# A change to a kernel

A Trainium2 kernel in Tile. Each change is traced through the code before it is run; then its result is given, and at the end why.

## The inputs

From the reference program:

~~~python
D_MODEL = 1024
BATCH = 1
SEQ = 1024
DEPTH = 1
CTX_LEN = 256
GRID_W = 64
CHUNK = 128
ROWS_PER_CHUNK = CHUNK // GRID_W
MIX_W = D_MODEL
S5_W = D_MODEL // 4
GM_W = MIX_W - S5_W
GM_HEAD_DIM = 128
GM_HEADS = GM_W // GM_HEAD_DIM
S5_GROUP = 16
S5_GROUPS = S5_W // S5_GROUP
S5_STATE = 64
IN_COLS = S5_W + 2 * GM_W
N_EXPERTS = 16
CAPACITY_FACTOR = 2
D_FF = 2816
ALPHA = (2.0 * DEPTH) ** 0.25
BETA = (8.0 * DEPTH) ** -0.25
LN_EPS = 1e-6
kernel_name = 'hybrid_gmlp_s5_ecmoe_prefix_dit_block'
_first_inputs = setup_inputs
_narrow_inputs = setup_inputs
~~~

The reference program's inputs, by name, type and shape:

~~~text
x: float32 [1, 1024, 1024]
c: float32 [1, 1024]
ctx: float32 [1, 256, 1024]
c_ctx: float32 [1024]
w_ada: float32 [1, 1024, 6144]
b_ada: float32 [1, 6144]
w_in: float32 [1, 1024, 1792]
gm_ws: float32 [1, 6, 128, 128]
gm_bs: float32 [1, 6, 128]
s5_a_re: float32 [1, 2, 16, 64]
s5_a_im: float32 [1, 2, 16, 64]
s5_log_step: float32 [1, 2, 16]
s5_b_re: float32 [1, 2, 16, 64, 16]
s5_b_im: float32 [1, 2, 16, 64, 16]
s5_c_re: float32 [1, 2, 16, 16, 64]
s5_c_im: float32 [1, 2, 16, 16, 64]
s5_d: float32 [1, 16, 16]
s5_w_glu: float32 [1, 256, 256]
s5_b_glu: float32 [1, 256]
w_out: float32 [1, 1024, 1024]
ln1_g: float32 [1, 1024]
ln1_b: float32 [1, 1024]
w_router: float32 [1, 1024, 16]
moe_w_gate: float32 [1, 16, 1024, 2816]
moe_w_up: float32 [1, 16, 1024, 2816]
moe_w_down: float32 [1, 16, 2816, 1024]
ln2_g: float32 [1, 1024]
ln2_b: float32 [1, 1024]
~~~

## The kernel

This version passes the check below. Parts that the changes do not touch are left out, as marked.

~~~python
import collections
import itertools
import math
from contextlib import ExitStack
import concourse.bass as bass
import concourse.tile as tile
from concourse import mybir
from concourse._compat import with_exitstack
F32 = mybir.dt.float32
F32R = mybir.dt.float32r
BF = mybir.dt.bfloat16
I32 = mybir.dt.int32
AF = mybir.ActivationFunctionType
OP = mybir.AluOpType
PSUM = bass.MemoryType.PSUM
D = 1024
SEQ = 1024
NT = SEQ // 128
E = 16
DFF = 2816
ALPHA = 2.0 ** 0.25
LN_EPS = 1e-6
MAGIC = 12582912.0
PI = math.pi
PPE = 33
PULL0 = 9
PULL1 = 1
PULL2 = 4.5
AHEAD = 3
NH = 4
NR = 1
FREE = 0, 4, 0, 2, 0, 0, 1, 1
FREE2 = 1
LASTMM = (0, 0), (0, 1), (1, 0), (1, 1), (2, 0), (3, 0), (2, 1), (3, 1)
STEPS = 3
WAIT = 20
LATE = 494, 509, 513, 517, 521, 523
FINAL = 508, 510, 512, 514, 516, 518, 520, 522, 525, 526
SPREAD = 28
WHOLE = 0, 2, 4, 6, 10, 12, 16, 18, 514, 517, 520, 523, 525, 526, 527
SMALL = [("ident", 128), ("combo", 130), ("before", 128), ("cc", 16), ("b_ada", 48), ("gm_bs", 6), ("b_glu", 2),
         ("w_router", 128), ("dcol", 8), ("id2", 16), ("tidx", 8), ("pidx", 1), ("slots", 128)]
LAG = 1, 2, 3, 4
HOLD = 0
EARLY = 2
HDVE = (1,)
MDVE = ()
START = "a0 a1 a2 a3 a4 a5 x0 a6 a7 w0 x1 x2 p w1".split()
PULLA = 2
CARRY = 0.0
HSACT = 1, 1, 1, 1, 1, 1, 1, 1
HMACT = 1, 1, 1, 1, 1, 1, 1, 1
ADAT = 0, 4
WO3 = 0
WODVE = 0, 1, 2, 3
UDRAIN = 4
GPOOL = 1
PULLS = 2
W8 = 6
W9 = 8
N1 = 0
XB = 3
def bc(ap, shape):
    return ap.to_broadcast(shape)
class S5:
    def __init__(self, nc, pool, psum, psum_tr, ident, id2, dcol):
        self.nc, self.ps, self.ptr = nc, psum, psum_tr
        self.ident, self.id2, self.dcol = ident, id2, dcol
        self.half = [pool, pool]
    def more(self, pool):
        self.half[1] = pool
    def t(self, name, *shape, tag=None, q=0):
        return self.half[q % 2].tile([128, *shape], F32, name=name, tag=tag or name)
    def exp(self, out, x, w):
        nc, v = self.nc, self.nc.vector
        xc, n, r, p = w[:, 0], w[:, 1], w[:, 2], w[:, 3]
        v.tensor_scalar(xc, x, -88.0, 88.3, op0=OP.max, op1=OP.min)
        v.tensor_scalar(n, xc, 1.4426950408889634, MAGIC, op0=OP.mult, op1=OP.add)
        v.tensor_scalar(n, n, -MAGIC, None, op0=OP.add)
        v.scalar_tensor_tensor(r, n, -0.693359375, xc, op0=OP.mult, op1=OP.add)
        v.scalar_tensor_tensor(r, n, 2.12194440e-4, r, op0=OP.mult, op1=OP.add)
        v.tensor_scalar(p, r, 1.0 / 5040, None, op0=OP.mult)
# ... lines 83 to 87 left out
    def cmul(self, o, a, b, t, v):
        v.tensor_tensor(t[0], a[0], b[0], OP.mult)
        v.tensor_tensor(t[1], a[1], b[1], OP.mult)
        v.tensor_tensor(t[2], a[0], b[1], OP.mult)
        v.tensor_tensor(t[3], a[1], b[0], OP.mult)
        v.tensor_tensor(o[0], t[0], t[1], OP.subtract)
        v.tensor_tensor(o[1], t[2], t[3], OP.add)
    def powers(self, out, base, n, t, sq, v):
# ... lines 96 to 100 left out
        while k < n:
            nxt = (sq[0][:, :, i:i + 1], sq[1][:, :, i:i + 1])
            self.cmul(nxt, cur, cur, [x[:, :, 0:1] for x in t], v)
            m = min(k, n - k)
            self.cmul([o[:, :, k:k + m] for o in out], [o[:, :, 0:m] for o in out],
                      [bc(x, [128, 16, m]) for x in nxt], [x[:, :, 0:m] for x in t], v)
            cur, k, i = nxt, k + m, i + 1
            yield
        return cur
    def flip(self, out, src, n, order, v):
        for c in range(2):
            o = out[c].rearrange("p (q d r) k -> p q d r k", q=4, d=2)
            s = src[c].rearrange("p (q d r) k -> p q d r k", q=4, d=2)
            for d in range(2):
                x = s[:, :, d, :, 0:n]
                v.tensor_copy(o[:, :, d], x if order[d] > 0 else x[:, :, :, ::-1])
    def load(self, src):
        self.par = self.t("par", 4, 160, tag="z0").rearrange("p a b -> p (a b)")
        self.nc.sync.dma_start(self.par[:, 0:560], src[:, 0:560])
    def load_c(self, src):
        self.pc = self.t("pc", 2, 256).rearrange("p a b -> p (a b)")
        self.nc.sync.dma_start(self.pc, src[:, 560:1072])
# ... lines 123 to 127 left out
        def parts(o, n, b):
            return [scr[:, o + 16 * b * i:o + 16 * b * (i + 1)].rearrange("p (a b) -> p a b", b=b) for i in range(n)]
# ... lines 130 to 228 left out
    def tmps(self, *shape):
        n = math.prod(shape)
        x = [self.t(f"tmp{i}", 320)[:, 0:n] for i in range(2)]
        if len(shape) == 3:
            return [y.rearrange("p (a b c) -> p a b c", a=shape[0], b=shape[1]) for y in x]
        return [y.rearrange("p (a b) -> p a b", a=shape[0]) for y in x]
# ... lines 235 to 248 left out
    def lift_b(self, q):
        c = slice(4 * q, 4 * q + 4)
        sh = [128, 4, 8, 16]
        self.bl = [self.t(f"bl{i}", 4, 8, 16, tag=f"bp{i}", q=q) for i in range(2)]
        yield from self.cmul2(self.bl, [bc(x[:, c, :, None], sh) for x in self.pb],
                              [bc(x[:, c, None, :], sh) for x in self.bb])
        for i in range(2):
            for gp in range(2):
                rows = slice(64 * gp, 64 * gp + 64)
                self.nc.vector.tensor_scalar(self.bz[i][rows, :, 16 * gp:16 * gp + 16], self.bb[i][rows, c],
                                             -1.0 if i else 1.0, None, op0=OP.mult)
    def turn_b(self):
        blT = [self.t(f"blT{i}", 4, 128) for i in range(2)]
        for i in range(2):
            ps = self.ptr()
            for k in range(4):
                self.nc.tensor.transpose(ps[:, k * 128:(k + 1) * 128], self.bl[i][:, k].rearrange("p j h -> p (j h)"),
                                         self.ident)
            self.nc.scalar.activation(blT[i].rearrange("p c x -> p (c x)"), ps, AF.Copy)
        return blT
    def lift_c(self, q):
        c = slice(4 * q, 4 * q + 4)
        sh = [128, 4, 9, 16]
        cri = [self.pc[:, 256 * i:256 * i + 256].rearrange("p (c h) -> p c h", h=16) for i in range(2)]
        self.cx = [self.t(f"cx{i}", 4, 9, 16, q=q) for i in range(2)]
        yield from self.cmul2(self.cx, [bc(x[:, c, :, None], sh) for x in self.pa],
                              [bc(x[:, c, None, :], sh) for x in cri])
    def phasors(self, q):
        c = slice(4 * q, 4 * q + 4)
        sh = [128, 4, 10, 16]
        e = [self.t(f"e{i}", 4, 160, q=q) for i in range(2)]
        yield from self.cmul2([x.rearrange("p c (a b) -> p c a b", a=10) for x in e],
                   [bc(x[:, c, :, None], sh) for x in self.ea], [bc(x[:, c, None, :], sh) for x in self.eb])
        return e
# ... lines 283 to 361 left out
    def read(self, q, u, mm, P, T, cx):
        nc = self.nc
        out = [mm(), mm()]
        for r in range(2):
# ... lines 366 to 369 left out
            for d in range(2):
                cc = d * 2 + r
                for i in range(2):
                    for gp in range(2):
                        rows = slice(gp * 64, gp * 64 + 64)
                        nc.tensor.matmul(o[gp], P[i][rows, cc, :],
                                         cx[i][rows, cc, 1 - d:9 - d, :].rearrange("p b h -> p (b h)"),
                                         start=False, stop=(d == 1 and i == 1))
        return [ps[:, 0:256].rearrange("p (r i h) -> p r i h", r=2, i=8) for ps in out]
@with_exitstack
def block_kernel(ctx: ExitStack, tc: tile.TileContext, a: dict, out: bass.AP):
    nc = tc.nc
    v, act, pe, pool = nc.vector, nc.scalar, nc.tensor, nc.gpsimd
    dram = ctx.enter_context(tc.tile_pool(name="dram", bufs=1, space=bass.MemoryType.DRAM))
    K = ctx.enter_context(tc.tile_pool(name="consts", bufs=1))
    S_ = ctx.enter_context(tc.tile_pool(name="slots", bufs=1))
    ctx.enter_context(tc.manual_schedule())
    pp = tc.tile_pool(name="psum", bufs=1, space=PSUM)
    banks = {"pool": pp.__enter__(), "mm": 2, "sp": 2, "tr": 2, "ac": 1, "rk": 1}
    def bank(name):
        return banks["pool"].tile([128, 512], F32, name=name, bufs=banks[name])
    def mm():
        return bank("mm")
    def trp():
        return bank("tr")
    def acp():
        return bank("ac")
    turn = itertools.cycle(("ac", "rk"))
    def acp2():
        return bank(next(turn))
    x_d = a["x"].rearrange("(t p) d -> t p d", p=128)
    mix_d = dram.tile([NT, 128, 768], F32, name="mix_d")
    n2_d = dram.tile([SEQ, D], F32, name="n2_d")
    tz_d = dram.tile([4, 32, 512], F32, name="tz_d")
    g_d = dram.tile([2, D], F32, name="g_d")
    acc_d = dram.tile([SEQ, D], F32, name="acc_d")
    src = [a["w_ada"][i] for i in range(8)] + [a["w_in"][i] for i in range(3)]
    ada_at, w_at = {}, {0: 9, 1: 10}
    pair = 0
    for h in range(1, 6):
        for i in range(2):
            if h < 4:
                ada_at[pair] = len(src)
                src += [a["w_ada"][8 + 2 * pair], a["w_ada"][9 + 2 * pair]]
                pair += 1
            if h < 5 and i == 0:
                w_at[h + 1] = len(src)
                src.append(a["w_in"][h + 2])
    wo_at = len(src)
    src += [a["w_out"][i] for i in (1, 2, 3, 0)]
    n_pre = len(src)
    seq = []
    for e in range(E):
        for n in range(6):
            g = 2 if n < 5 else 1
            b = e * PPE + n * 6
            seq += [(e, n, "g", j, b + j) for j in range(g)]
            seq += [(e, n, "u", j, b + g + j) for j in range(g)]
            if n:
                seq += [(e, n - 1, "d", j, b - 2 + j) for j in range(2)]
        seq += [(e, 5, "d", 0, e * PPE + 32)]
    queue = [("w", i) for i in range(len(seq))]
    for i, item in zip(LATE, [("l2", 0), *(("acc", i) for i in range(NT // 2)), ("last", 0)]):
        queue.insert(queue.index(("w", i)), item)
    queue = [("gate", i) for i in range(4)] + queue
    load_item = {"w": lambda t, i, eng: eng.dma_start(t, a["w_moe"][seq[i][4]]),
                 "gate": lambda t, i, eng: eng.dma_start(t, a["w_ada"][20 + i])}
    raw = {}
    state = {"next": 0}
    turns = dict.fromkeys(("big", "raw", "wh", "wl"), 0)
    free = collections.deque((S_, f"s{i}") for i in (8, 9, 10, 12))
    held = {}
    def slot(name, kind, shape, dtype=F32):
        first, n = {"big": (0, 8), "raw": (8, 2), "wh": (10, 2), "wl": (12, 2)}[kind]
        i = first + turns[kind] % n
        turns[kind] += 1
        return S_.tile(shape, dtype, name=name, tag=f"s{i}")
    def load_pre(i):
        raw[i] = slot("raw", "big" if i < 8 else "raw", [128, 2048])
        nc.sync.dma_start(raw[i], src[i])
    def load_next(eng=nc.sync):
        i = state["next"]
        if i < n_pre:
            load_pre(i)
        elif i < n_pre + len(queue):
            item = queue[i - n_pre]
            held[item] = pl, tag = free.popleft()
            raw[item] = pl.tile([128, 2048], F32, name="raw", tag=tag)
            load_item[item[0]](raw[item], item[1], eng)
        state["next"] = i + 1
    def load_to(n, eng=nc.sync):
        while state["next"] < n_pre + n:
            load_next(eng)
    sp = K.tile([128, a["small"].shape[1]], F32, name="sp")
    nc.sync.dma_start(sp, a["small"])
    off = {}
    o = 0
    for name, w in SMALL:
        off[name] = sp[:, o:o + w]
        o += w
    ident, combo, before = off["ident"], off["combo"], off["before"]
    bcol = off["b_ada"].rearrange("p (c o) -> p c o", o=1)
    w_r = off["w_router"].rearrange("p (k e) -> p k e", e=E)
    mhalf = K.tile([128, 8], F32, name="mhalf")
    v.memset(mhalf, -0.5)
    def stats(x, st, mv, rstd, w=512):
        for i in range(x.shape[1] // w):
            v.bn_stats(st[:, i], x[:, i * w:(i + 1) * w])
        end_stats(st, mv, rstd)
    def end_stats(st, mv, rstd):
        v.bn_aggr(mv, st)
        pool.tensor_scalar(rstd, mv[:, 1:2], LN_EPS, None, op0=OP.add)
        pool.tensor_tensor(rstd, rstd, mhalf[:, 0:1], OP.pow)
    def open_pool(name, side=None):
        c = tc.tile_pool(name=name, bufs=1, side=side) if side else tc.tile_pool(name=name, bufs=1)
        return c, c.__enter__()
    def close(c):
        c.__exit__(None, None, None)
    def finish_stats(st):
        mv = K.tile([128, 2], F32, name="mv", bufs=3)
        rstd = K.tile([128, 1], F32, name="rstd", bufs=3)
        end_stats(st, mv, rstd)
        return mv, rstd
    def row_stats(x):
        st = K.tile([128, 2, 6], F32, name="st", bufs=3)
        for i in range(2):
            v.bn_stats(st[:, i], x[:, i * 512:(i + 1) * 512])
        return finish_stats(st)
# ... lines 498 to 506 left out
    NI = len(items)
    tok, turned, xm = {}, {}, {}
    def tok_load(i):
        if i >= NI:
            return
        kind, t = items[i]
        xt = X_.tile([128, D], F32, name="xt", bufs=XB)
        nc.sync.dma_start(xt, x_d[t] if kind == "x" else a["ctx"][t * 128:(t + 1) * 128])
        tok[i] = [xt, None]
    def tok_stats(i):
        if i < NI:
            tok[i][1] = row_stats(tok[i][0])
    def tok_norm(i):
        if i < NI:
            xt, (mv, rstd) = tok[i]
            v.tensor_scalar(xt, xt, mv[:, 0:1], rstd, op0=OP.subtract, op1=OP.mult)
    def tok_turn(i):
        if i >= NI:
            return
        xt = tok.pop(i)[0]
        turned[i] = []
        for half in range(2):
            p = trp()
            for c in range(4):
                k = 4 * half + c
                pe.transpose(p[:, c * 128:(c + 1) * 128], xt[:, k * 128:(k + 1) * 128], ident)
            turned[i].append(p)
    def take(i):
        kind, t = items[i]
        s = slice(t % 2 * 128, t % 2 * 128 + 128)
        return [x[:, :, s] for x in xm[kind, t // 2]]
    def tok_mod(i, parts=(0, 1)):
        if i >= NI:
            return
        kind, t = items[i]
        if t % 2 == 0 and 0 in parts:
            xm[kind, t // 2] = [slot(n, "big", [128, 8, 256], F32R) for n in ("xmH", "xmL")]
        mod = mod1[:, :, 0 if kind == "x" else 1]
        hi, lo = take(i)
        for half in parts:
            p = turned[i][half]
            t = X_.tile([128, 4, 128], F32, name="xmt", bufs=2)
# ... lines 549 to 558 left out
    def ada_piece(i, p):
        t = raw.pop(i).rearrange("p (k n) -> p k n", k=8)
        for r in range(2):
            for c in range(4):
                k = 2 * c + r
                pe.matmul(p[32 * c:32 * c + 32], s_t[:, k, :], t[:, k, :], start=(r == 0), stop=(r == 1),
                          tile_position=(0, 32 * c))
    def ada_pair(i, j, pl, tag, bufs):
        p = mm()
        ada_piece(i, p[:, 0:256])
        ada_piece(j, p[:, 256:512])
        rows = pl.tile([128, 512], F32, name="arow", tag=tag, bufs=bufs)
        act.activation(rows, p, AF.Copy)
        return rows
    def conv_w(i, first=8):
        h = slot("wh", "wh", [128, 8, 256], F32R)
        l = slot("wl", "wl", [128, 8, 256], F32R)
        t = raw[i].rearrange("p (k n) -> p k n", k=8)
        act.activation(h, t, AF.Copy)
        for eng, s in ((v, slice(0, first)), (pool, slice(first, 8))):
            if s.start < s.stop:
                eng.tensor_tensor(l[:, s], t[:, s], h[:, s].bitcast(F32), OP.subtract)
        return h, l
    def proj(p, xh, xl, w):
        for k in range(8):
            pe.matmul(p, xh[:, k], w[0][:, k], start=(k == 0), stop=False)
            pe.matmul(p, xh[:, k], w[1][:, k], start=False, stop=False)
            pe.matmul(p, xl[:, k], w[0][:, k], start=False, stop=(k == 7))
    zk = Z_.tile([128, 8, 256], F32, name="zk")
    def z_s5(i):
        kind, t = items[i]
        if kind == "c":
            t += 6
        p = mm()
        proj(p[:, 0:256], *take(i), ws5)
        z = X_.tile([128, 256], F32, name="zs5", bufs=2)
        act.activation(z, p[:, 0:256], AF.Copy)
        pool.dma_start(zk[t * 16:(t + 1) * 16], z)
    def by_group(q, t, s):
        act.activation(t[s], zk.rearrange("p j (g h) -> p g j h", h=16)[s, 4 * q:4 * q + 4, ::-1], AF.Copy)
        return t.rearrange("p g j h -> p g (j h)")
    ctx_done, lat_done = [], []
    ready, driven, built, read = [], [], [], []
    def lifted(q):
        yield from s5.lift_b(q)
        yield from s5.lift_c(q)
        while len(driven) < q:
            yield "pause"
        blT = s5.turn_b()
        e = yield from s5.phasors(q)
        ready.append((e, blT))
        yield from s5.toeplitz(q, act.dma_start, tz_d)
        built.append((s5.T, s5.cx))
    def lift_flow():
# ... lines 613 to 615 left out
        U = A_.tile([128, 16, 160], F32, name="U")
        u.append(U)
        c = slice(96, 128)
        for q2 in range(2):
            zts = [by_group(2 * q2 + q, A_.tile([128, 4, 8, 16], F32, name="zt", tag=f"bp{q}"), c) for q in range(2)]
# ... lines 621 to 628 left out
        for q in range(1, 4):
            while len(read) < q - 1:
                yield "pause"
            yield from lifted(q)
    u = []
    def s5_flow():
        while not lat_done or not u:
            yield "pause"
        U = u[0]
        for q2 in range(2):
            zts = [by_group(2 * q2 + q, H_.tile([128, 4, 8, 16], F32, name="zt", bufs=2), slice(0, 128))
# ... lines 640 to 647 left out
        yk = Z_.tile([128, 8, 256], F32, name="yk", tag="zk")
        yield "pause"
        for q in range(4):
            while len(ready) <= q:
                yield "pause"
            e, blT = ready[q]
# ... lines 654 to 656 left out
            P = s5.P
            yield "pause"
            while len(built) <= q:
                yield "pause"
            r = s5.read(q, U, acp2, P, *built[q])
# ... lines 662 to 667 left out
        G_ = later["G"]
        gT = G_.tile([128, 2, SEQ], F32, name="gT")
        wglu = G_.tile([128, 2, 256], F32, name="wglu")
# ... lines 671 to 689 left out
        for ch, s, p in halves:
            sg = G_.tile([128, 512], F32, name="sg", bufs=4)
# ... lines 692 to 694 left out
        for (ch, s, p), sg in zip(halves, sgs):
            (pool if s.start and GPOOL else v).tensor_tensor(sg, sg, gT[:, ch, s], OP.mult)
        yield "pause"
        for (ch, s, p), sg in zip(halves, sgs):
            act.activation(sH[0][:, ch, s], sg, AF.Copy)
        yield "pause"
        for (ch, s, p), sg in zip(halves, sgs):
            (pool if s.start and GPOOL else v).tensor_tensor(sL[0][:, ch, s], sg, sH[0][:, ch, s].bitcast(F32),
                                                             OP.subtract)
    sH, sL, heads_last, later = [], [], [], {}
    flows = [lift_flow(), s5_flow()]
    left = [0.0]
    def pull(n):
        left[0] = min(left[0], CARRY) + n
        for f in flows[::-1]:
            while left[0] > 0:
                y = next(f, "pause")
                if y == "pause":
                    break
                left[0] -= y or 1.0
# ... lines 715 to 723 left out
    s_t = K.tile([128, 8, 32], F32, name="s_t")
    v.memset(s_t, 0.0)
    act.activation(s_t[:, :, 0:2], off["cc"].rearrange("p (k c) -> p k c", c=2), AF.Silu)
    mod1 = K.tile([128, 16, 2], F32, name="mod1")
    mod2 = K.tile([128, 16], F32, name="mod2")
# ... lines 729 to 733 left out
    ws = W_.tile([128, 6, 128], F32, name="ws")
    def ada_cols(i, rows):
        for c in range(2):
            k = 2 * i + c
            pe.matmul(cols1[:, 2 * k:2 * k + 2], rows[:, c * 128:(c + 1) * 128], combo[:, 0:2], start=True, stop=True)
    rows = []
    for i in range(8):
        p = mm()
        ada_piece(i, p[:, 0:256])
        rows.append(X_.tile([128, 256], F32, name="arow", tag="xmt", bufs=2))
# ... lines 744 to 763 left out
    live, stored = {}, []
    def head_a(h, t):
        p = mm()
        proj(p[:, 0:256], *take(t + 2), wc)
        uv = W_.tile([128, 256], F32, name="uv", bufs=LAG[3] + 2)
        st = W_.tile([128, 8], F32, name="hst", bufs=4)
        if HSACT[t]:
            act.activation(uv[:, 128:256], p[:, 128:256], AF.Gelu_apprx_tanh, accum_out=st[:, 0:1])
            act.activation(uv[:, 0:128], p[:, 0:128], AF.Gelu_apprx_tanh)
            pool.tensor_scalar(st[:, 1:2], st[:, 0:1], -1.0 / 128, None, op0=OP.mult)
        else:
            act.activation(uv, p[:, 0:256], AF.Gelu_apprx_tanh)
        live[h, t] = [uv, st]
    def head_s(h, t):
        uv, st = live[h, t]
        x = uv[:, 128:256]
        if HSACT[t]:
            act.activation(W_.tile([128, 128], BF, name="hjunk"), x, AF.Square, bias=st[:, 1:2], scale=1.0,
# ... lines 782 to 787 left out
        mv = W_.tile([128, 2], F32, name="hmv", bufs=3)
# ... lines 789 to 792 left out
    def head_n(h, t):
        uv, st = live[h, t]
        act.activation(uv[:, 128:256], uv[:, 128:256], AF.Identity, scale=st[:, 3:4], bias=st[:, 4:5])
    def head_p(h, t):
        p = bank("sp")
        pe.matmul(p[:, 0:128], ws[:, h, :], live[h, t][0][:, 128:256], start=True, stop=True)
        live[h, t].append(p)
    def head_m(h, t):
        uv, _, p = live.pop((h, t))
        u, x = uv[:, 0:128], uv[:, 128:256]
        if HMACT[t]:
            act.activation(x, p[:, 0:128], AF.Identity, bias=off["gm_bs"][:, h:h + 1], scale=1.0)
            pool.tensor_tensor(u, u, x, OP.mult)
        else:
            v.scalar_tensor_tensor(u, p[:, 0:128], off["gm_bs"][:, h:h + 1], u, op0=OP.add, op1=OP.mult)
        stored.append((mix_d[t, :, h * 128:(h + 1) * 128], u))
    units = [(h, t) for h in range(6) for t in range(NT)]
    NU = len(units)
    def unit(i):
        if i < NU:
            head_a(*units[i])
        for f, lag in zip((head_s, head_n, head_p), LAG):
            if 0 <= i - lag < NU:
                f(*units[i - lag])
        if stored:
            act.dma_start(*stored.pop(0))
        if 0 <= i - LAG[3] < NU:
            head_m(*units[i - LAG[3]])
    arows = {}
    def ada_a(n):
        arows[n] = ada_pair(ada_at[n], ada_at[n] + 1, H_, "arow", 1)
        load_next()
        load_next()
# ... lines 826 to 843 left out
    def conv_wo(i):
        t = raw[wo_at + i].rearrange("p (k n) -> p k n", k=2)
        wo_slots.append([(S_, f"s{(turns['big'] + n) % 8}") for n in range(2)])
        h, l = [slot(n, "big", [128, 2, D], F32R) for n in ("woH", "woL")]
        if i in WODVE:
            v.tensor_copy(h, t)
        else:
            act.activation(h, t, AF.Copy)
        v.tensor_tensor(l, t, h.bitcast(F32), OP.subtract)
        k = 2 * ((i + 1) % 4)
        wo[k] = h[:, 0], l[:, 0]
        wo[k + 1] = h[:, 1], l[:, 1]
    loaded = {}
    def b_load(t):
        ml = B_.tile([128, 768], F32, name="ml", bufs=2)
        nc.sync.dma_start(ml, mix_d[t])
        xt = B_.tile([128, D], F32, name="xr", bufs=3)
        nc.sync.dma_start(xt, x_d[t])
        loaded[t] = ml, xt
    mixT = {}
    def b_tr(t):
        ml = loaded[t][0]
        mh = B_.tile([128, 6, 128], F32R, name="mh", bufs=2)
        mL = B_.tile([128, 6, 128], F32R, name="mL", bufs=2)
        for c0, n in ((0, 4), (4, 2)):
            p = trp()
            for c in range(n):
                pe.transpose(p[:, c * 128:(c + 1) * 128], ml[:, (c0 + c) * 128:(c0 + c + 1) * 128], ident)
            x = p[:, 0:n * 128].rearrange("p (c k) -> p c k", c=n)
            act.activation(mh[:, c0:c0 + n], x, AF.Copy)
            v.tensor_tensor(mL[:, c0:c0 + n], x, mh[:, c0:c0 + n].bitcast(F32), OP.subtract)
        mixT[t] = mh, mL
    def b_mm(t, half, between=None):
# ... lines 877 to 880 left out
        for i, k in enumerate((2, 3, 4, 5, 6, 7, 0, 1)):
            xh, xl = (sH[0][:, k, s], sL[0][:, k, s]) if k < 2 else (mh[:, k - 2], mL[:, k - 2])
            wh, wl = wo[k]
            if between and i <= LAG[3] + 1:
                between(i)
            pe.matmul(p, xh, wh[:, n], start=(i == 0), stop=False)
# ... lines 887 to 932 left out
    for i in range(NT, NU):
# ... lines 934 to 936 left out
        unit(i)
        if h < 4 and t in ADAT:
            ada_a(n_ada)
            n_ada += 1
        if n_ada - 1 in arows and t - 1 in ADAT:
            ada_b(n_ada - 1)
        if t == 2 and h + 1 < 6:
            wn = conv_w(w_at[h + 1])
            load_next()
# ... lines 946 to 950 left out
        if len(read) == 4 and not later:
# ... lines 952 to 955 left out
            g1row = B_.tile([128, D], F32, name="g1row")
            nc.sync.dma_start(g1row, bc(g_d[0:1], [128, D]))
        if h == 5 and t > LAG[3]:
            b_load(t - LAG[3] - 1)
    def last_units(k):
        unit(NU + k)
        if NT + k - LAG[3] - 1 < 3:
            b_load(NT + k - LAG[3] - 1)
# ... lines 964 to 973 left out
    R_ = ctx.enter_context(tc.tile_pool(name="route", bufs=1))
    pb2, B2_ = open_pool("phaseB2")
    aff = K.tile([128, NT, E], F32, name="aff")
    rank = K.tile([128, NT, E], F32, name="rank")
    aux = K.tile([128, NT, E, 5], BF, name="aux")
    ones1 = K.tile([128, 1], BF, name="ones1")
    v.memset(ones1, 1.0)
    w_rm = B2_.tile([128, 8, E], F32, name="w_rm")
# ... lines 982 to 985 left out
    shift_r = B2_.tile([1, E], F32, name="shift_r")
    v.tensor_copy(shift_r, p[0:1, 0:E])
    ones32 = B2_.tile([1, 128], F32, name="ones32")
# ... lines 989 to 993 left out
    def b_res(t, half, p):
        if half == 0:
            live_r[t] = [B_.tile([128, D], F32, name="r", bufs=2), None]
            st = K.tile([128, 2, 6], F32, name="st", bufs=3)
# ... lines 998 to 1006 left out
    def b_ln(t, store=True):
        r, (mv, rstd) = live_r[t]
        v.scalar_tensor_tensor(r, r, mv[:, 0:1], l1g, op0=OP.subtract, op1=OP.mult)
        v.scalar_tensor_tensor(r, r, rstd, l1b, op0=OP.mult, op1=OP.add)
        act.activation(accst[:, t % 2], r, AF.Copy, scale=ALPHA)
        if store:
            b_store(t)
        live_r[t][1] = row_stats(r)
    def b_store(t):
        act.dma_start(acc_d[t * 128:(t + 1) * 128], accst[:, t % 2])
    def b_norm(t):
        r, (mv, rstd) = live_r.pop(t)
        n2 = B2_.tile([128, D], F32, name="n2", bufs=2)
        v.tensor_scalar(n2, r, mv[:, 0:1], rstd, op0=OP.subtract, op1=OP.mult)
        nc.sync.dma_start(n2_d[t * 128:(t + 1) * 128], n2)
        live_n[t] = n2
    def mod_experts(out, p, k, dve):
        if dve:
            v.tensor_scalar(out, p, mod2[:, 8 + k:9 + k], mod2[:, k:k + 1], op0=OP.mult, op1=OP.add)
        else:
            act.activation(out, p, AF.Identity, scale=mod2[:, 8 + k:9 + k], bias=mod2[:, k:k + 1])
    def b_route_a(t, dve=HDVE):
        n2 = live_n.pop(t)
        hT = [B2_.tile([128, 512], F32, name=f"hT{i}", bufs=2) for i in range(2)]
# ... lines 1031 to 1040 left out
    def b_route_b(t):
        hT = live_h.pop(t)
        p = acp()
        for k in range(8):
            pe.matmul(p[:, 0:E], hT[k // 4][:, 128 * (k % 4):128 * (k % 4) + 128], w_rm[:, k], start=(k == 0),
                      stop=False)
        pe.matmul(p[:, 0:E], ones32, shift_r, start=False, stop=True)
        live_p[t] = p
    def b_soft(t):
        p = live_p.pop(t)
        sm = B2_.tile([128, 4], F32, name="sm", bufs=2)
        res = B2_.tile([128, E], F32, name="res", bufs=2)
        x = aff[:, t]
        v.tensor_reduce(sm[:, 0:1], p[:, 0:E], axis=mybir.AxisListType.X, op=OP.max)
        v.tensor_scalar(x, p[:, 0:E], sm[:, 0:1], None, op0=OP.subtract)
        act.activation(x, x, AF.Exp)
        v.tensor_reduce(sm[:, 1:2], x, axis=mybir.AxisListType.X, op=OP.add)
        v.reciprocal(sm[:, 2:3], sm[:, 1:2])
        v.tensor_scalar(x, x, sm[:, 2:3], None, op0=OP.mult)
        live_aff[t] = res
    def split_gate(t):
        res, x = live_aff.pop(t), aff[:, t]
        v.tensor_copy(aux[:, t, :, 2], x)
        v.tensor_tensor(res, x, aux[:, t, :, 2], OP.subtract)
        v.tensor_copy(aux[:, t, :, 3], res)
        v.tensor_tensor(res, res, aux[:, t, :, 3], OP.subtract)
        v.tensor_copy(aux[:, t, :, 4], res)
    row = B2_.tile([128, NT, 128], F32, name="affrow")
    ranks = []
    def rank_t(t):
        p = trp()
        pe.transpose(p[:, 0:128], aff[:, t, 0:1].to_broadcast([128, 128]), ident)
        act.activation(row[:, t], p[:, 0:128], AF.Copy)
    def rank_a(t):
        gt = B2_.tile([128, 2 * NT, 128], BF, name="gt")
        if t:
            v.tensor_tensor(gt[:, NT + 1:NT + 1 + t], bc(row[:, t:t + 1], [128, t, 128]),
                            bc(aff[:, 0:t, 0:1], [128, t, 128]), OP.is_le)
        s = aff[:, t, 0:1]
        v.tensor_scalar(gt[:, 0:t + 1], row[:, 0:t + 1], s, None, op0=OP.is_lt)
        v.scalar_tensor_tensor(gt[:, NT], row[:, t], s, before, op0=OP.is_equal, op1=OP.mult)
        live_gt[t] = gt
    def rank_b(t):
        if t == 0:
            ranks.append(bank("rk"))
        p, gt = ranks[0], live_gt.pop(t)
        for c in range(t + 1):
            pe.matmul(p[:, c:c + 1], gt[:, c], ones1, start=(t == 0), stop=False)
        for c in range(t):
            pe.matmul(p[:, t:t + 1], gt[:, NT + 1 + c], ones1, start=False, stop=False)
        pe.matmul(p[:, t:t + 1], gt[:, NT], ones1, start=False, stop=(t == NT - 1))
    accst = Z_.tile([128, 2, D], F32, name="accst", tag="zk")
    l1g = B2_.tile([128, D], F32, name="l1g")
    l1b = B2_.tile([128, D], F32, name="l1b")
# ... lines 1095 to 1124 left out
    def gate2(i, pl, tag, bufs):
        items = [("gate", 2 * i + j) for j in range(2)]
        arows[6 + i] = ada_pair(*items, pl, tag, bufs)
        free.extend(held[j] for j in items)
# ... lines 1129 to 1171 left out
    C_ = ctx.enter_context(tc.tile_pool(name="phaseC", bufs=1))
    pp = tc.tile_pool(name="psumC", bufs=1, space=PSUM)
# ... lines 1174 to 1176 left out
    slots = off["slots"]
    def rank_rest():
        scr = C_.tile([128, 1024], F32, name="scr", tag="place")
# ... lines 1180 to 1183 left out
        over, same = [bf[:, i:i + 128].rearrange("p (t e) -> p t e", e=E) for i in (256, 384)]
# ... lines 1185 to 1190 left out
        def count(m, n):
            p = bank("rk")
            q = p[:, 0:n * E].rearrange("p (c e) -> p c e", e=E)
            for t in range(NT):
                pe.matmul(q, onesb, m[:, t], start=(t == 0), stop=(t == NT - 1))
            return q
        def ahead(m):
            p = bank("rk")
            q = p[:, 0:NT * E].rearrange("p (t e) -> p t e", e=E)
            pe.matmul(q, beforeb, m, start=True, stop=False)
            for t in range(NT - 1):
                pe.matmul(q[:, t + 1:], onesb, bc(m[:, t:t + 1], [128, NT - 1 - t, E]), start=False,
                          stop=(t == NT - 2))
            return q
# ... lines 1205 to 1230 left out
        c = count(over[:, :, None], 1)
        v.tensor_scalar(cand[:, 0:1], c, -1.0, 128.0, op0=OP.mult, op1=OP.add)
        c = ahead(same)
        m = enough[:, :, 0]
        v.tensor_tensor(m, c, bc(cand[:, 0:1], [128, NT, E]), OP.is_lt)
        v.tensor_tensor(m, m, same, OP.mult)
        v.tensor_tensor(over, m, over, OP.add)
        yield
        c = ahead(over)
        v.scalar_tensor_tensor(key, over, -1024.0, c, op0=OP.mult, op1=OP.add)
        v.tensor_scalar(rank[:, :, 1:E], key[:, :, 1:E], 1024.0, None, op0=OP.add)
    route = {}
    def route_flow(e):
        oh = R_.tile([128, NT, 128], BF, name="oh", bufs=1)
        if e:
            v.tensor_tensor(oh, bc(slots[:, None, :], [128, NT, 128]), bc(rank[:, :, e:e + 1], [128, NT, 128]),
                            OP.is_equal)
        else:
            for c in range(NT):
                v.tensor_scalar(oh[:, c], slots, rank[:, c, 0:1], None, op0=OP.is_equal)
        yield
        p = trp()
        for c in range(NT):
            pe.matmul(p[:, 0:5], oh[:, c], aux[:, c, e, :], start=(c == 0), stop=(c == NT - 1))
        ax = R_.tile([128, 8], F32, name="ax", bufs=3)
        idx = R_.tile([128, 1], I32, name="idx", bufs=3)
        v.tensor_copy(ax[:, 1:5], p[:, 1:5])
        v.scalar_tensor_tensor(idx, p[:, 0:1], 128.0, ax[:, 1:2], op0=OP.mult, op1=OP.add)
        v.tensor_tensor(ax[:, 5:6], ax[:, 2:3], ax[:, 3:4], OP.add)
        v.tensor_tensor(ax[:, 6:7], ax[:, 5:6], ax[:, 4:5], OP.add)
        xg = C_.tile([128, D], F32, name="xg", tag="yt")
        pool.indirect_dma_start(out=xg, out_offset=None, in_=n2_d,
                                in_offset=bass.IndirectOffsetOnAxis(ap=idx[:, :1], axis=0))
        for i in range(WAIT if e > 1 else 5):
            yield "gather" if i == 0 else None
        XH = C_.tile([128, 8, 128], F32R, name="XH", bufs=2)
        XL = C_.tile([128, 8, 128], F32R, name="XL", bufs=2)
        ts = []
        for half in range(2):
            p = trp()
            for c in range(4):
                k = 4 * half + c
                pe.transpose(p[:, c * 128:(c + 1) * 128], xg[:, k * 128:(k + 1) * 128], ident)
            t = C_.tile([128, 4, 128], F32, name="xgt", tag="arow", bufs=2)
            for c in range(4):
                mod_experts(t[:, c], p[:, c * 128:(c + 1) * 128], 4 * half + c, e == 0 and half)
            ts.append(t)
            yield
        for half in range(2):
            s = slice(4 * half, 4 * half + 4)
            act.activation(XH[:, s], ts[half], AF.Copy)
            v.tensor_tensor(XL[:, s], ts[half], XH[:, s].bitcast(F32), OP.subtract)
        route[e] = XH, XL, ax, idx, ts
    def load_acc(t, i, eng):
        assert len(added) == E - 1
        nc.sync.dma_start(t.rearrange("p (u d) -> p u d", u=2),
                          acc_d[256 * i:256 * i + 256].rearrange("(u p) d -> p u d", u=2))
    def load_last(t, i, eng):
        assert len(added) == E - 1
        pool.indirect_dma_start(out=t[:, 0:D], out_offset=None, in_=acc_d,
                                in_offset=bass.IndirectOffsetOnAxis(ap=route[E - 1][3][:, :1], axis=0))
    added = []
    load_item |= {"acc": load_acc, "last": load_last, "l2": lambda t, i, eng: None}
    l2rows = []
    def spread_l2():
        l2 = raw["l2", 0]
        for i in range(2):
            for m in halves:
                p = mm()
                r = slice(32 * i, 32 * i + 1)
                pe.matmul(p, combo[r, 2:130], l2rows[0][r, m], start=True, stop=True)
                act.activation(l2[:, D * i:][:, m], p, AF.Copy)
    out_f = out.rearrange("o t d -> (o t) d")
    def last_flow():
        l2g, l2b = raw["l2", 0][:, 0:D], raw["l2", 0][:, D:]
        work, sts, stores = [], [], []
        for k in range(NT + 2):
            if k < NT:
                work.append(raw["acc", k // 2][:, D * (k % 2):][:, 0:D])
                st = C_.tile([128, 5], F32, name="fst", bufs=4)
                sts.append(st)
                act.activation(R_.tile([128, D], BF, name="junk", tag="oh"), work[k], AF.Copy, accum_out=st[:, 0:1])
                pool.tensor_scalar(st[:, 1:2], st[:, 0:1], 1.0 / D, None, op0=OP.mult)
                pool.tensor_scalar(st[:, 4:5], st[:, 0:1], -1.0 / D, None, op0=OP.mult)
            if 0 < k <= NT:
                st = sts[k - 1]
                act.activation(R_.tile([128, D], BF, name="junk", tag="oh"), work[k - 1], AF.Square, bias=st[:, 4:5],
                               scale=1.0, accum_out=st[:, 2:3])
                pool.tensor_scalar(st[:, 3:4], st[:, 2:3], 1.0 / D, LN_EPS, op0=OP.mult, op1=OP.add)
                pool.tensor_tensor(st[:, 3:4], st[:, 3:4], mhalf[:, 0:1], OP.pow)
            if k > 1:
                x, st = work[k - 2], sts[k - 2]
                v.scalar_tensor_tensor(x, x, st[:, 1:2], l2g, op0=OP.subtract, op1=OP.mult)
                v.scalar_tensor_tensor(x, x, st[:, 3:4], l2b, op0=OP.mult, op1=OP.add)
                stores.append((128 * (k - 2), x))
            if state["next"] >= n_pre + len(queue):
                while stores:
                    r, x = stores.pop(0)
                    nc.sync.dma_start(out_f[r:r + 128], x)
            yield
    def last_rows():
        l2g, l2b = raw["l2", 0][:, 0:D], raw["l2", 0][:, D:]
        yt = C_.tile([128, D], F32, name="yt")
        st = K.tile([128, 2, 6], F32, name="st", bufs=3)
# ... lines 1335 to 1340 left out
        v.scalar_tensor_tensor(yt, yt, rstd, l2b, op0=OP.mult, op1=OP.add)
# ... lines 1342 to 1345 left out
    def conv_next():
        if cpos[0] >= len(seq):
            return
        i = cpos[0]
        cpos[0] += 1
        x = raw.pop(("w", i))
        if i in WHOLE:
            conv[i] = x, None
            return
        h = C_.tile([128, 2048], F32R, name="eh", bufs=NH)
        pl, tag = spare[0]
        l = pl.tile([128, 2048], F32R, name="el", tag=tag)
        spare[0], held["w", i] = held["w", i], spare[0]
        act.activation(h, x, AF.Copy)
        v.tensor_tensor(l, x, h.bitcast(F32), OP.subtract)
        conv[i] = h, l
    at = {q[:4]: i for i, q in enumerate(seq)}
    def hidden_t(n):
        hs = cur.pop(("hid", n))
        nk = 4 if n < 5 else 2
        p = trp()
        for c in range(nk):
            pe.transpose(p[:, c * 128:(c + 1) * 128], hs[:, c * 128:(c + 1) * 128], ident)
        if at[e, n, "d", 0] in WHOLE:
            t = C_.tile([128, 512], F32, name="t", tag="tH", bufs=2)
            act.activation(t[:, 0:nk * 128], p[:, 0:nk * 128], AF.Copy)
            cur["t", n] = t, None
            return
        tH = C_.tile([128, 512], F32R, name="tH", bufs=2)
        tL = C_.tile([128, 512], F32R, name="tL", bufs=2)
        act.activation(tH[:, 0:nk * 128], p[:, 0:nk * 128], AF.Copy)
        v.tensor_tensor(tL[:, 0:nk * 128], p[:, 0:nk * 128], tH[:, 0:nk * 128].bitcast(F32), OP.subtract)
        cur["t", n] = tH, tL
    ranking = rank_rest()
    tail = last_flow()
    for y in route_flow(0):
        if y == "gather":
            gate2(1, C_, "hs", 2)
            for k in range(max(EARLY, STEPS)):
                if k < STEPS:
                    next(ranking)
                if k < EARLY:
                    conv_next()
            while free:
                load_next(pool)
    for _ in range(AHEAD - EARLY):
        conv_next()
    nxt = None
    cur = {}
    n_scat = 0
    for i, (e, n, kind, j, _) in enumerate(seq):
        XH, XL, ax, idx, XW = route[e]
        if n == 0 and kind == "g" and j == 0:
            nxt = itertools.chain(iter([None] * HOLD) if e == 0 else (), ranking if e == 0 else (), route_flow(e + 1) if e + 1 < E else ())
            cur["y"] = [acp(), acp()]
        h, l = conv.pop(i)
        if kind == "g" and j == 1 and n > 0:
            hidden_t(n - 1)
        if kind == "d" and n > 2 and j == 1:
            hidden_t(n + 1)
        if kind in "gu":
            if j == 0:
                cur[kind] = mm()
            w = 512 if n < 5 else 256
            kk = 2048 // w
            hh = h.rearrange("p (k n) -> p k n", k=kk)
            p = cur[kind][:, 0:w]
            if l is not None:
                ll = l.rearrange("p (k n) -> p k n", k=kk)
            for c in range(kk):
                k = kk * j + c
                if l is None:
                    pe.matmul(p, XW[k // 4][:, k % 4], hh[:, c], start=(k == 0), stop=(k == 7))
                    continue
                pe.matmul(p, XH[:, k], hh[:, c], start=(k == 0), stop=False)
                pe.matmul(p, XH[:, k], ll[:, c], start=False, stop=False)
                pe.matmul(p, XL[:, k], hh[:, c], start=False, stop=(k == 7))
            if k == 7 and kind == "g":
                hs = C_.tile([128, 512], F32, name="hs", bufs=2)
                act.activation(hs[:, 0:w], p, AF.Silu)
                cur["hs"] = hs
            elif k == 7:
                hs = cur["hs"]
                v.tensor_tensor(hs[:, 0:w], p, hs[:, 0:w], OP.mult)
                cur["hid", n] = hs
        else:
            tH, tL = cur["t", n]
            hh = h.rearrange("p (k n) -> p k n", k=2)
            if l is not None:
                ll = l.rearrange("p (k n) -> p k n", k=2)
            for half, c in itertools.product(range(2), range(2)):
                k = 2 * j + c
                first = n == 0 and k == 0
                last = n == 5 and k == 1
                sl = slice(k * 128, (k + 1) * 128)
                y = cur["y"][half]
                m = halves[half]
                if l is None:
                    pe.matmul(y, tH[:, sl], hh[:, c, m], start=first, stop=last)
                    continue
                pe.matmul(y, tH[:, sl], hh[:, c, m], start=first, stop=False)
                pe.matmul(y, tH[:, sl], ll[:, c, m], start=False, stop=False)
                pe.matmul(y, tL[:, sl], hh[:, c, m], start=False, stop=last)
            if n == 5:
                if e == E - 1:
                    last_rows()
                    break
                yt = C_.tile([128, D], F32, name="yt", bufs=1)
                for half in range(2):
                    m = slice(512 * half, 512 * half + 512)
                    v.scalar_tensor_tensor(yt[:, m], cur["y"][half], ax[:, 6:7], g2row[:, m], op0=OP.mult,
                                           op1=OP.mult)
                pool.indirect_dma_start(out=acc_d, out_offset=bass.IndirectOffsetOnAxis(ap=idx[:, :1], axis=0),
                                        in_=yt, in_offset=None, compute_op=OP.add)
                added.append(e)
        free.append(held["w", i])
        load_next()
        if i == 0:
            ada_b(7)
        if i == 8:
            g2row = C_.tile([128, D], F32, name="g2row")
            nc.sync.dma_start(g2row, bc(g_d[1:2], [128, D]))
        if i == len(seq) - 60:
            l2rows.append(C_.tile([128, D], F32, name="l2rows", tag="place"))
            for r in range(2):
                nc.sync.dma_start(l2rows[0][32 * r:32 * r + 1], a["lnrows"][2 + r:3 + r])
        if i == len(seq) - SPREAD:
            spread_l2()
        for _ in range(FINAL.count(i)):
            next(tail)
        next(nxt, None)
        conv_next()
        if n == 5 and kind == "d":
            for _ in nxt:
                pass
    pp.__exit__(None, None, None)
def kernel(**inputs):
    import numpy as _np
    import concourse.bacc as _bacc
    import concourse.tile as _tile
    from concourse import mybir as _mybir
    from concourse.bass_utils import run_bass_kernel_spmd as _run
    g = {k: _np.asarray(x) for k, x in inputs.items()}
    f32 = _np.float32
    con = _np.ascontiguousarray
    def kp(w):
        return w.reshape(-1, 128, w.shape[1]).transpose(1, 0, 2)
    def split(w, n):
        p, k, m = w.shape
        return w.reshape(p, k, m // n, n).transpose(2, 0, 1, 3).reshape(m // n, p, k * n)
    arr = {}
    arr["x"] = g["x"][0]
    arr["ctx"] = g["ctx"][0]
    arr["w_ada"] = split(kp(g["w_ada"][0]), 256)
    arr["b_ada"] = g["b_ada"]
    w_in = kp(g["w_in"][0])
    u, vv = w_in[:, :, 256:1024], w_in[:, :, 1024:1792]
    chunks = [w_in[:, :, 0:256]]
    for h in range(6):
        s = slice(128 * h, 128 * h + 128)
        chunks.append(_np.concatenate([u[:, :, s], vv[:, :, s]], axis=2))
    arr["w_in"] = _np.stack([c.reshape(128, 2048) for c in chunks])
    arr["gm_ws"] = g["gm_ws"][0].transpose(2, 0, 1)
    arr["w_glu"] = kp(g["s5_w_glu"][0])
    arr["w_out"] = kp(g["w_out"][0]).reshape(128, 4, 2, D).transpose(1, 0, 2, 3).reshape(4, 128, 2048)
    arr["lnrows"] = _np.concatenate([g["ln1_g"], g["ln1_b"], g["ln2_g"], g["ln2_b"]], axis=0)
    def cols(m):
        m = m.reshape(2, 4, 2, 2, 64, *m.shape[3:])
        m = _np.moveaxis(m, (3, 4, 1, 0, 2), (0, 1, 2, 3, 4))
        return m.reshape(128, -1)
    ls = _np.broadcast_to(g["s5_log_step"][0][:, :, None], (2, 16, 64))
    arr["s5par"] = _np.concatenate(
        [cols(g["s5_a_re"][0]), cols(g["s5_a_im"][0]), cols(ls), cols(g["s5_b_re"][0]), cols(g["s5_b_im"][0]),
         cols(g["s5_c_re"][0].transpose(0, 1, 3, 2)), cols(g["s5_c_im"][0].transpose(0, 1, 3, 2))], axis=1)
    combo = _np.zeros((128, 130), f32)
    for r in range(4):
        combo[32 * r, 0] = 1.0
        combo[32 * r + 1, 1] = 1.0
        combo[32 * r, 2:] = 1.0
# ... lines 1525 to 1527 left out
    id2[0:32] = _np.tile(_np.eye(16, dtype=f32), (2, 1))
# ... lines 1529 to 1563 left out
    for name, x in arr.items():
        x = con(x)
        arrays[f"in_{name}"] = x
        args[name] = nc.dram_tensor(f"in_{name}", x.shape, _mybir.dt.from_np(x.dtype), kind="ExternalInput").ap()
    o = nc.dram_tensor("out_0", (1, SEQ, D), _mybir.dt.float32, kind="ExternalOutput").ap()
# ... lines 1569 to 1573 left out
~~~

## The check

Each version is built for the chip and then run in the instruction-level simulator with its race detector on. The run must end, and the outputs must be finite and agree with the reference within bounds. A version can fail by a data race, a semaphore race, a deadlock, NaN or inf, wrong values, a read of memory that it has not written, or a refusal by the build. The simulator fills memory that was never written with NaN and refuses most reads of bytes that still belong to an earlier tile. Tile gives a tile its slot at its first write; tiles of one tag take their slots in the order in which the code first writes them, while other ready work may be reordered; a deadlock over slots is found when the kernel is built.

## Change 1, to the kernel above

~~~diff
--- before.py
+++ after.py
@@ -33,7 +33,7 @@
 FREE2 = 1
 LASTMM = (0, 0), (0, 1), (1, 0), (1, 1), (2, 0), (3, 0), (2, 1), (3, 1)
 STEPS = 3
-WAIT = 20
+WAIT = 12
 LATE = 494, 509, 513, 517, 521, 523
 FINAL = 508, 510, 512, 514, 516, 518, 520, 522, 525, 526
 SPREAD = 28
@@ -428,6 +428,9 @@
             if n:
                 seq += [(e, n - 1, "d", j, b - 2 + j) for j in range(2)]
         seq += [(e, 5, "d", 0, e * PPE + 32)]
+    for i in range(len(seq) - 3, 0, -1):
+        if seq[i][1:4] == (5, "d", 0):
+            seq[i:i + 3] = seq[i + 1], seq[i + 2], seq[i]
     queue = [("w", i) for i in range(len(seq))]
     for i, item in zip(LATE, [("l2", 0), *(("acc", i) for i in range(NT // 2)), ("last", 0)]):
         queue.insert(queue.index(("w", i)), item)
@@ -1274,11 +1277,14 @@
             t = C_.tile([128, 4, 128], F32, name="xgt", tag="arow", bufs=2)
             for c in range(4):
                 mod_experts(t[:, c], p[:, c * 128:(c + 1) * 128], 4 * half + c, e == 0 and half)
+                if c < 3:
+                    yield
             ts.append(t)
             yield
         for half in range(2):
             s = slice(4 * half, 4 * half + 4)
             act.activation(XH[:, s], ts[half], AF.Copy)
+            yield
             v.tensor_tensor(XL[:, s], ts[half], XH[:, s].bitcast(F32), OP.subtract)
         route[e] = XH, XL, ax, idx, ts
     def load_acc(t, i, eng):
@@ -1397,6 +1403,7 @@
         XH, XL, ax, idx, XW = route[e]
         if n == 0 and kind == "g" and j == 0:
             nxt = itertools.chain(iter([None] * HOLD) if e == 0 else (), ranking if e == 0 else (), route_flow(e + 1) if e + 1 < E else ())
+        if n == 0 and kind == "d" and j == 0:
             cur["y"] = [acp(), acp()]
         h, l = conv.pop(i)
         if kind == "g" and j == 1 and n > 0:
@@ -1475,7 +1482,7 @@
             next(tail)
         next(nxt, None)
         conv_next()
-        if n == 5 and kind == "d":
+        if n == 4 and kind == "d" and j == 1:
             for _ in nxt:
                 pass
     pp.__exit__(None, None, None)
~~~

### Trace

1. Hunks in order.
 - `WAIT` 20→12: fewer idle yields between the gather of `xg` and its transposes for e > 1.
 - The `seq` loop moves each expert's `(5,"d",0)` item two places later, behind the next expert's first two `g` items. Touches `at`, `queue`, conv order and slots.
 - `route_flow`: three more yields per half, and one between the `XH` and `XL` writes.
 - `cur["y"] = [acp(), acp()]` moves from the first `g` to `n == 0, "d", j == 0`.
 - The `nxt` drain moves from `n == 5` to `n == 4, j == 1`.

2. The swap. Each expert has 4 + 4·6 + 4 + 1 = 33 items. For e=0, `(0,5,d,0)` sits at 32. After the swap, 32 = (1,0,g,0), 33 = (1,0,g,1), 34 = (0,5,d,0). Middle, e=7: 263→265. For e=14: 494→496. For e=15 the item is at 527, above the first i of 525, so it stays. The descending scan moves no item twice. Each tuple carries its DRAM index `seq[i][4]`, so the weights follow. `at` is built afterwards. None of the moved indices is in `WHOLE` (494 to 496 lie below 514, and 32 to 34 above 18). This closes.

3. Is `route[e+1]` there at position 32? `(0,4,d,1)` is at 31, where `for _ in nxt: pass` runs to `route[e] = XH, XL, ax, idx, ts`. Yes. At 34 the loop takes `route[0]` again, so `ax` and `idx` are expert 0's. The ring `ax` has `bufs=3`: experts 0, 1 and 2 are live at 34, so it fits.

4. Are the accumulators of two experts mixed? At 32 and 33 only `mm()` is touched. At 34 `cur["y"]` is still expert 0's pair, and `stop` comes with `n == 5 and k == 1`. The new pair comes at (1,0,d,0), position 41, with `start=first`. On e=0 it is made before first use. Closed by the moved condition.

5. Is `cur["t", 5]` intact? `hidden_t(5)` runs at 31. `hidden_t(0)` of expert 1 runs at 38, after the read at 34. `hs` has two buffers, and `hidden_t(5)` has already popped its tile. This holds.

6. The tag `yt`. In `route_flow`: `xg = C_.tile([128, D], F32, name="xg", tag="yt")`. In the loop: `yt = C_.tile([128, D], F32, name="yt", bufs=1)`. Both share one slot. By hand:
 - i=32: `nxt` becomes `route_flow(2)`; `next(nxt, None)` writes `oh` and stops at the first yield.
 - i=33: `next` computes `idx`, and the gather first-writes `xg`, then `yield "gather"`.
 - i=34: `v.scalar_tensor_tensor(yt[:, m], cur["y"][half], ...)` first-writes `yt`.
 - `WAIT` is 12: the yields cover 33 to 44, and `pe.transpose(..., xg[...], ident)` is written at 45, with the second half at 49.
 So `yt` needs the slot while `xg` still has readers that come 11 and 15 items later. In the old order `yt` was written at 32 before the next `route_flow` began at 33.

7. Can the wait be met? `ctx.enter_context(tc.manual_schedule())` is in force; taken as keeping each engine's written order, VectorE stands at the `yt` write at 34. Behind it on VectorE are the `el` subtractions (`v.tensor_tensor(l, x, ...)`) of `conv_next` and the `hs` products. With `AHEAD = 3`, the conversion for item 38 is written after 34, and PE's item 38 reads that `l`. The Trainium skill calls VectorE strict FIFO and says MATMULs keep program order. PE therefore stops at 38 and never reaches the transposes at 45. The cycle is VectorE `yt` → PE transpose of `xg` → PE item 38 → VectorE `l` → VectorE `yt`.

8. Would reordering free it? Data alone would let the transposes pass the blocked matmuls, since they read only `xg` and `ident`. That demands that both halves' transposes overtake whole items on PE, which the manual schedule is there to prevent. A doubt remains, but a small one.

9. `assert len(added) == E - 1`: the fifteenth `added.append` moves from 494 to 496, while `LATE` stays at 509 for `acc` 0. That item has queue index 514 and loads at i = 510 − S, S being the slots in circulation. S ≤ 14 is safe and 15 would trip the assertion. The lines that fill `free` further are left out, so this stays open.

10. Extra yields: the `nxt` drain takes whatever is left before position 32. The `XH` to `XL` split leaves both written before `route[e]` is set. Closed.

11. Ranking: the `xg`/`yt` cycle comes first, from expert 0's end at i=34, and repeats for experts up to 13. The assertion is only possible. The forecast is a slot deadlock found at the build.

Verdict before the run: it deadlocks (chance of passing: 6 in 100).

### Result

The version deadlocked.

~~~text
DeadlockException: Deadlock detected!
Tile yt_6658 (needed by I-6659, InstTensorScalarPtr from kernel.py::1463) is waiting for a slot of tag 'yt' (without tag= or offset=, a tile's tag is its name) of pool 'phaseC' (bufs=1); all of that tag's slots are held by xg_6638.
If the tiles on a line above must be live at the same time, raise bufs= for their tag or give some of them another tag.
  line 1576, in kernel: with _tile.TileContext(nc) as tc:
~~~

## Trying a fix

Step 6 found it, and step 7 closes the cycle: `yt_6658`, needed by `I-6659`, waits for the only `yt` slot, held by `xg_6638`. The repair must write expert 2's gather after item 34's scatter; delaying each later flow one item needs no second slot.

~~~diff
--- before.py
+++ after.py
@@ -1403,5 +1403,5 @@
         XH, XL, ax, idx, XW = route[e]
         if n == 0 and kind == "g" and j == 0:
-            nxt = itertools.chain(iter([None] * HOLD) if e == 0 else (), ranking if e == 0 else (), route_flow(e + 1) if e + 1 < E else ())
+            nxt = itertools.chain(iter([None] * (HOLD if e == 0 else 1)), ranking if e == 0 else (), route_flow(e + 1) if e + 1 < E else ())
         if n == 0 and kind == "d" and j == 0:
             cur["y"] = [acp(), acp()]
~~~

Now `oh` comes at 33 and the gather after the scatter of 34. The transposes come at 46 and 50, the flow ends near 56, well before the drain at 64 and the next `yt` at 67. The load positions stay, and the message arose at the context's exit, so the assertion on `added` had passed. The risk left is a fault in left-out lines or in the stretched `tr` bank use that the first deadlock hid. Chance of passing: 88 in 100.

The patched version passed the check.

The run confirms that one idle item lets the build order `yt` and `xg`; the patched version was not run on a chip. The patch cures the fault and keeps every hunk of the change. It gives up one item between the flow's end and the drain, from `route_flow(2)` on. A tag of its own for `xg` would be another repair, if 4 KiB per partition is free. The gather could then stay before the scatter, so "The repair must write" above holds only for a repair that keeps the one slot, each engine's written order and the transposes of `xg` behind the scatter. The run tests no hunk alone.

## Why change 1 failed

The rule that decides the case comes from the stated check: tiles of one tag are first written in the order in which the code writes them, so with `bufs=1` the earlier tile's last reader must be able to run before the later tile's first write. Before the change, `yt` was written at item 32, before the next flow started at 33, and that order kept the next `xg` from taking the slot first. The circle of waits also rests on each engine keeping its written order.

On a chip. The build stops while the instructions are being ordered, so no program exists and nothing reaches a chip.

The trace in hindsight. The forecast was right, and by the true cause. Step 6 decided it. Step 7 is false at "PE therefore stops at 38": three conversions precede the loop, so the end of item 34 converts item 37, and TensorE stops there. The cycle is unchanged. Step 4's "At 32 and 33 only `mm()` is touched" is too narrow: at the end of item 33 `route_flow(2)` also takes a bank with `p = trp()`, though the pair in `cur["y"]` stays untouched, so its conclusion stands. Step 1's "each expert's" is too wide, as step 2 shows: expert 15's item stays at 527. Step 7 also rested on an assumed meaning of `manual_schedule()`; the deadlock settles step 8's doubt that reordering might free the slot. Step 9 was left open because lines filling `free` are left out. The patched version keeps the same swap and the same load positions, so the assertion did not trip there.

To carry over. When a work item is moved past the point where a generator for the next work starts, list the first writes of every tag that the two share, in written order. Where the tag has no free slot left, check that the holder's last reader can run before the next first write. A reader written after that write is safe only if neither its data nor its engine's order makes it wait for something behind the write.
